# A change to a kernel

A Trainium2 kernel in Tile. Each change is traced through the code before it is run; then its result is given, and at the end why.

## The inputs

From the reference program:

~~~python
D_MODEL = 1024
BATCH = 1
SEQ = 512
DEPTH = 2
M_HEADS = 4
M_HEAD_DIM = 256
M_WIDTH = M_HEADS * M_HEAD_DIM
M_CHUNK = 128
CONV_WIDTH = 5
ATT_SLOTS = 8
ATT_HEAD_DIM = 64
ATT_PATTERNS = ((128, 1), (512, 4), (2048, 16))
N_PATTERNS = 3
ATT_HEADS = ATT_SLOTS * N_PATTERNS
ATT_WIDTH = ATT_HEADS * ATT_HEAD_DIM
ATT_OUT = ATT_SLOTS * ATT_HEAD_DIM
D_FF = -(-8 * D_MODEL // (3 * 256)) * 256
DN_ALPHA = (2 * DEPTH) ** 0.25
DN_BETA = (8 * DEPTH) ** -0.25
LN_EPS = 1e-5
NEG = -1e30
IN_SECTIONS = (2 * M_WIDTH, M_WIDTH, M_WIDTH, 4 * M_HEADS, 3 * ATT_WIDTH, 2 * D_MODEL)
N_IN = sum(IN_SECTIONS)
kernel_name = "hybrid_mlstm_dilated_alibi_deepnorm_adaln"
_drawn_inputs = setup_inputs
def setup_inputs(seed: int = 0) -> dict:
    key = jax.random.key(seed)
    ks = jax.random.split(key, 24)
    def nrm(k, shape, scale):
        return jax.random.normal(k, shape, jnp.float32) * scale
    f_bias = jnp.linspace(3.0, 6.0, M_HEADS, dtype=jnp.float32)
    b_gates = jnp.concatenate([
        nrm(ks[3], (DEPTH, M_HEADS), 0.1),
        f_bias + nrm(ks[4], (DEPTH, M_HEADS), 0.1),
        nrm(ks[5], (DEPTH, M_HEADS), 0.1),
        f_bias + nrm(ks[6], (DEPTH, M_HEADS), 0.1)], axis=-1)
    return {
        "x": nrm(ks[0], (BATCH, SEQ, D_MODEL), 1.0),
        "c": nrm(ks[1], (BATCH, D_MODEL), 1.0),
        "w_in": nrm(ks[2], (DEPTH, D_MODEL, N_IN), D_MODEL ** -0.5),
        "b_gates": b_gates,
        "conv_w": nrm(ks[7], (DEPTH, CONV_WIDTH, 2 * M_WIDTH), CONV_WIDTH ** -0.5),
        "conv_b": nrm(ks[8], (DEPTH, 2 * M_WIDTH), 0.02),
        "gn_w": 1.0 + nrm(ks[9], (DEPTH, M_WIDTH), 0.02),
        "w_a": nrm(ks[10], (DEPTH, M_WIDTH, D_MODEL), M_WIDTH ** -0.5),
        "w_b": nrm(ks[11], (DEPTH, ATT_OUT, D_MODEL), ATT_OUT ** -0.5),
        "w_out": nrm(ks[12], (DEPTH, D_MODEL, D_MODEL), DN_BETA * D_MODEL ** -0.5),
        "w_ada": nrm(ks[13], (DEPTH, D_MODEL, 6 * D_MODEL), 0.5 * D_MODEL ** -0.5),
        "b_ada": nrm(ks[14], (DEPTH, 6 * D_MODEL), 0.02),
        "ln1_g": 1.0 + nrm(ks[15], (DEPTH, D_MODEL), 0.02),
        "ln1_b": nrm(ks[16], (DEPTH, D_MODEL), 0.02),
        "w1": nrm(ks[17], (DEPTH, D_MODEL, D_FF), D_MODEL ** -0.5),
        "w3": nrm(ks[18], (DEPTH, D_MODEL, D_FF), D_MODEL ** -0.5),
        "w2": nrm(ks[19], (DEPTH, D_FF, D_MODEL), DN_BETA * D_FF ** -0.5),
        "ln2_g": 1.0 + nrm(ks[20], (DEPTH, D_MODEL), 0.02),
        "ln2_b": nrm(ks[21], (DEPTH, D_MODEL), 0.02),
    }
def setup_inputs(seed=0):
    import zlib
    import numpy as np
    out = dict(_drawn_inputs(seed))
    spreads = {}
    factors = {'conv_w': 6.289, 'conv_b': 200.0, 'gn_w': 55.25, 'b_ada': 5.943, 'w_b': 2.935}
    for name, (base, spread) in spreads.items():
        noise = np.random.default_rng([zlib.crc32(name.encode()), seed]).standard_normal(out[name].shape)
        drawn = base * np.exp(spread * noise) if base else spread * noise
        out[name] = __import__('jax').numpy.asarray(drawn.astype(out[name].dtype))
    for name, factor in factors.items():
        out[name] = (out[name] * factor).astype(out[name].dtype)
    return out
~~~

## The kernel

This version passes the check below. Parts that the changes do not touch are left out, as marked.

~~~python
import math
from contextlib import ExitStack
import numpy as np
import concourse.bass as bass
import concourse.tile as tile
from concourse import mybir
from concourse.masks import make_identity
from concourse._compat import with_exitstack
F32 = mybir.dt.float32
F32R = mybir.dt.float32r
AF = mybir.ActivationFunctionType
ALU = mybir.AluOpType
PSUM = bass.MemoryType.PSUM
P = 128
T = 512
D = 1024
KT = 8
NT = 4
MH = 4
NV = 258
DFF = 2816
FT = DFF // P
EPS = 1e-5
NEG = -1e30
RAW = 2
XS = 4
WA = 3
XD_ = 3
FIRST = tuple((f, 1) for f in range(KT))
NF = 1
NM = 8
AV = 'gS'
GORD = (0, 1, 2)
GP = ()
GQ = (0, 1)
MV = 'gA'
GC = 2
GA = 1
UL = 0
AR = 1
SD = ((0, 0, 0.5, 1, 1.5, 3, 3.5, 4, 4.5, 5, 5), (1, 1.5, 2, 2, 2.5, 4, 5.5, 6, 6.5, 7, 7))
SF = ((0, 0, 0.5, 1, 2, 3, 3), (1.5, 2.5, 3.5, 4, 5, 6, 6))
AQL = (3, 3, 4, 4, 5, 5, 6, 6)
AQS = (7.5, 7.5, 8, 8, 9, 9, 9, 9)
TT = 0
MID = 14
TAIL = 6
ENG = {mybir.EngineType.PE, mybir.EngineType.DVE, mybir.EngineType.Activation, mybir.EngineType.Pool}
QT = "ggnn"
OE = (1, 1)
OW = ((0, 2), (1, 0), (1, 2))
PF = (False, False)
BG = 1
POOL = ("wqk",)
WV = (1, 1)
SP = (1, 1)
HO = ((0, 0), (0, 1), (1, 0), (0, 2), (1, 1), (0, 3), (1, 2), (1, 3))
HALF = 4
NA = 2
Q = 18
VB = 5
COL_K = 1024
COL_V = 2048
COL_O = 3072
COL_G = 4096
COL_A = 4112
COL_BR = 8720
WIN = (0, 64, 192, 256)
@with_exitstack
def encoder(ctx: ExitStack, tc: tile.TileContext, a, depth):
    nc = tc.nc
    alpha = 4 ** 0.25
    V, S, G, Y = nc.vector, nc.scalar, nc.gpsimd, nc.sync
    mm = nc.tensor.matmul
    base = ctx.enter_context(tc.tile_pool(name="base", bufs=1))
    wpool = ctx.enter_context(tc.tile_pool(name="wpool", bufs=2))
    psum = ctx.enter_context(tc.tile_pool(name="psum", bufs=2, space=PSUM))
    dram = ctx.enter_context(tc.tile_pool(name="dram", bufs=1, space=bass.MemoryType.DRAM))
    def pool(stack, name, side=None):
        return stack.enter_context(tc.tile_pool(name=name, bufs=1, side=side, reuse_waits="tile"))
    def ps_tile(tag, name, shape=(P, T)):
        return psum.tile(list(shape), F32, tag=tag, name=name)
    def raw_tile(name):
        return wpool.tile([P, 2048], F32, tag="raw", name=name, bufs=RAW)
    def split(hi, lo, src, eng=None):
        S.copy(hi, src)
        (eng or V).tensor_tensor(lo, src, hi.bitcast(F32), op=ALU.subtract)
    def mm3(out, lh, ll, rh, rl, first, last):
        mm(out, lh, rh, start=first, stop=False)
        mm(out, lh, rl, start=False, stop=False)
        mm(out, ll, rh, start=False, stop=last)
    ident = base.tile([P, P], F32, name="ident")
    make_identity(nc, ident)
    ones = base.tile([P, 1], F32, name="ones")
    G.memset(ones[:], 1.0)
    mhalf = base.tile([P, 8], F32, name="mhalf")
    G.memset(mhalf[:], -0.5)
    qsc = base.tile([P, 4], F32, name="qsc")
    tri = base.tile([P, 2, P], F32, name="tri")
    sel = base.tile([P, 8, P], F32R, name="sel")
    def load_consts():
        Y.dma_start(tri[:], a["tri"].rearrange("d s t -> s d t"))
        t = raw_tile("selraw")
        Y.dma_start(t[:, :1024], a["sel"].rearrange("p j m -> p (j m)"))
        V.tensor_copy(sel[:].rearrange("p j m -> p (j m)"), t[:, :1024])
    def w_feature(src, ktiles, name, own=None, count=2, eng=None):
        n = src.shape[1]
        cols = 2048 // ktiles
        srcv = src.rearrange("(k p) n -> p k n", p=P)
        for c0 in range(0, n, cols):
            cw = min(cols, n - c0)
            raw = raw_tile(name)
            rv = raw[:, :ktiles * cw].rearrange("p (k n) -> p k n", k=ktiles)
            Y.dma_start(rv, srcv[:, :, c0:c0 + cw])
            for j in range(cw // P):
                r = rv[:, :, j * P:(j + 1) * P]
                if own is not None and c0 // P + j < count:
                    yield split_own(r, ktiles, own, eng)
                    continue
                wh = wpool.tile([P, ktiles, P], F32R, tag="wh", name=name + "h")
                wl = wpool.tile([P, ktiles, P], F32R, tag="wl", name=name + "l")
                split(wh[:], wl[:], r, G if name in POOL else V)
                yield [wh[:, k, :] for k in range(ktiles)], [wl[:, k, :] for k in range(ktiles)]
    def split_own(r, ktiles, own, eng):
        out = [], []
        for k in range(0, ktiles, 4):
            wh, wl = own(), own()
            split(wh[:], wl[:], r[:, k:k + 4, :], eng)
            for o, w in zip(out, (wh, wl)):
                o.extend(w[:, i, :] for i in range(4))
        return out
    def w_token(src, c0, cw, ktiles, name, own=None, own_k=(), early=False):
        srcv = src.rearrange("(k p) n -> p k n", p=P)
        per_raw = 2048 // cw
        per = 1024 // cw
        cuts = list(range(0, ktiles, per_raw)) + [ktiles]
        raws = []
        def load():
            i = len(raws)
            if i + 1 < len(cuts):
                k0, k1 = cuts[i], cuts[i + 1]
                raw = raw_tile(name)
                raws.append(raw[:, :(k1 - k0) * cw].rearrange("p (k n) -> p k n", n=cw))
                Y.dma_start(raws[i], srcv[:, k0:k1, c0:c0 + cw])
        if early:
            load()
        for i, (k0, k1) in enumerate(zip(cuts, cuts[1:])):
            load()
            rv = raws[i]
            for j in range(0, k1 - k0, per):
                m = min(per, k1 - k0 - j)
                if k0 + j in own_k:
                    for h in range(m):
                        wh, wl = own(), own()
                        split(wh[:], wl[:], rv[:, j + h, :])
                        yield wh[:], wl[:]
                else:
                    wh = wpool.tile([P, per, cw], F32R, tag="wh", name=name + "h")
                    wl = wpool.tile([P, per, cw], F32R, tag="wl", name=name + "l")
                    split(wh[:, :m], wl[:, :m], rv[:, j:j + m, :])
                    for h in range(m):
                        yield wh[:, h, :], wl[:, h, :]
    def gemm_f(w, rhs, ktiles, name, tag="g"):
        wh, wl = w
        ps = ps_tile(tag, name)
        bg_step()
        for k in range(ktiles):
            rh, rl = rhs[k]
            mm3(ps[:], wh[k], wl[k], rh, rl, k == 0, k == ktiles - 1)
        return ps
    def gemm_halves(ws, rhs, ktiles, names, tags, mid=None, at=0):
        pss = [ps_tile(t, n) for t, n in zip(tags, names)]
        n = 0
        for h in range(2):
            hs = slice(256 * h, 256 * h + 256)
            for ps, (wh, wl) in zip(pss, ws):
                for k in range(ktiles):
                    if mid and n == at:
                        mid()
                    n += 1
                    rh, rl = rhs[k]
                    mm3(ps[:, hs], wh[k], wl[k], rh[:, hs], rl[:, hs], k == 0, k == ktiles - 1)
        return pss
    def load_vecs(l):
        rows = wpool.tile([P, 2, P], F32, tag="vrows", name="vrows", bufs=1)
# ... lines 186 to 199 left out
        cols = base.tile([P, 2, P], F32, tag="vcols", name="vcols", bufs=2)
        V.tensor_copy(cols[:].rearrange("p a b -> p (a b)"), ps[:, 0:2 * P])
        bg = base.tile([P, 1], F32, tag="bg", name="bg", bufs=2)
# ... lines 203 to 205 left out
        gnh = base.tile([P, 8], F32, tag="gnh", name="gnh", bufs=2)
        V.tensor_scalar_mul(gnh[:], cols[:, 0, 96:104], 0.5)
        return dict(c=cols, bg=bg, gnh=gnh,
                    conv=lambda j, n: cols[:, 0, 16 * j + n:16 * j + n + 1],
                    convb=lambda n: cols[:, 0, 80 + n:81 + n],
                    ln1g=cols[:, 0, 104:112], ln1b=cols[:, 0, 112:120],
                    bada=cols[:, 1, 0:48], ln2g=cols[:, 1, 48:56], ln2b=cols[:, 1, 56:64])
    adarow = [[dram.tile([1, D], F32, name=f"adarow{l}_{i}") for i in range(2)] for l in range(depth)]
    hspill = [dram.tile([T, D], F32, name=f"hspill{i}") for i in range(2 * depth)]
    cact = base.tile([P, 8], F32, name="cact")
    def ada_acc(l, c0):
        raws = []
        def load(k):
            raws.append(wpool.tile([P, T], F32, tag="aw", name="aw", bufs=3))
            Y.dma_start(raws[k][:], a["w_ada"][l, k * P:(k + 1) * P, c0:c0 + T])
# ... lines 221 to 223 left out
        acc = wpool.tile([P, T], F32, tag="acc", name="acc", bufs=1)
        for k in range(KT):
# ... lines 226 to 228 left out
            if k == 0:
                V.tensor_scalar(acc[:], raws[k][:], c, None, op0=ALU.mult)
            else:
                V.scalar_tensor_tensor(acc[:], raws[k][:], c, acc[:], op0=ALU.mult, op1=ALU.add)
            yield acc
    def ada_cols(l, vec, sec, i, out):
        for acc in ada_acc(l, sec * D + i * T):
            yield
        yield
        ps = ps_tile("n", "adaps")
        for j in range(4):
            nc.tensor.transpose(ps[:, j * P:(j + 1) * P], acc[:, j * P:(j + 1) * P], ident[:])
        o = out[:, 4 * i:4 * i + 4]
        V.tensor_reduce(o, ps[:].rearrange("p (a b) -> p a b", a=4), mybir.AxisListType.X, ALU.add)
        V.tensor_tensor(o, o, vec["bada"][:, 8 * sec + 4 * i:8 * sec + 4 * i + 4], op=ALU.add)
    def ada_row(l, vec, sec, which, scale):
        col = base.tile([P, 8], F32, tag="acol", name="acol", bufs=1)
        for i in range(2):
            yield from ada_cols(l, vec, sec, i, col)
        yield
        V.tensor_scalar_mul(col[:], col[:], scale)
        ps = ps_tile("n", "adaps")
        nc.tensor.transpose(ps[0:8, 0:P], col[:], ident[:])
        row = wpool.tile([P, 2, P], F32, tag="vrows", name="arow", bufs=1)[0:8, 0, :]
        V.tensor_copy(row, ps[0:8, 0:P])
        (G, Y)[AR].dma_start(adarow[l][which].rearrange("o (n p) -> (o n) p", p=P), row)
    def affine_half(gc, bc, sc, sh, g, b, i):
        h = slice(4 * i, 4 * i + 4)
        if g is None:
            V.tensor_scalar_add(gc[:, h], sc[:, h], 1.0)
            V.tensor_copy(bc[:, h], sh[:, h])
        else:
            V.scalar_tensor_tensor(gc[:, h], sc[:, h], 1.0, g[:, h], op0=ALU.add, op1=ALU.mult)
            V.scalar_tensor_tensor(bc[:, h], sc[:, h], 1.0, b[:, h], op0=ALU.add, op1=ALU.mult)
            V.tensor_tensor(bc[:, h], bc[:, h], sh[:, h], op=ALU.add)
    def affine_cols():
        return [base.tile([P, 8], F32, tag=n, name=n, bufs=2) for n in ("gcol", "bcol", "scc", "shc")]
    def ada_affine(l, vec, sec_sh, sec_sc, g, b, aff):
        gc, bc, sc, sh = affine_cols()
        aff.append((gc, bc))
        for i in range(2):
            yield from ada_cols(l, vec, sec_sc, i, sc)
            yield from ada_cols(l, vec, sec_sh, i, sh)
            affine_half(gc, bc, sc, sh, g, b, i)
    background = []
    bg_rate = [1]
    def bg_step():
        for _ in range(bg_rate[0]):
            while background and next(background[0], "end") == "end":
                background.pop(0)
    def bg_finish():
        while background:
            bg_step()
    def ln_steps(lp, x, st, name, affine=None):
        stat = []
        def moments():
            mv = lp.tile([P, 2], F32, tag="mv", name=name + "mv", bufs=2)
            V.bn_aggr(mv[:], st[:])
            rs = lp.tile([P, 2], F32, tag="rs", name=name + "rs", bufs=2)
            V.tensor_scalar_add(rs[:, 0:1], mv[:, 1:2], EPS)
            G.tensor_tensor(rs[:, 1:2], rs[:, 0:1], mhalf[:, 0:1], op=ALU.pow)
            stat.extend((mv[:, 0:1], rs[:, 1:2]))
        def centre():
            V.scalar_tensor_tensor(x[:], x[:], stat[0], affine[0][:], op0=ALU.subtract, op1=ALU.mult)
        def scale():
            V.scalar_tensor_tensor(x[:], x[:], stat[1], affine[1][:], op0=ALU.mult, op1=ALU.add)
        def plain():
            V.tensor_scalar(x[:], x[:], stat[0], stat[1], op0=ALU.subtract, op1=ALU.mult)
        return [moments] + ([plain] if affine is None else [centre, scale])
    def to_u(lp, n, t, aff, u, name):
        gc, bc = aff[0]
        uh, ul = u
        sl = slice(t * P, (t + 1) * P)
        pss, uts = [], []
        def turn():
            for hf in range(2):
                ps = ps_tile("A" if hf == 0 else "S", name + "tp")
                for j in range(4):
                    f = 4 * hf + j
                    nc.tensor.transpose(ps[:, j * P:(j + 1) * P], n[:, f * P:(f + 1) * P], ident[:])
                pss.append(ps)
        def high(hf):
            ut = lp.tile([P, 4, P], F32, tag="ut", name=name + "ut", bufs=2)
            uts.append(ut)
            for j in range(4):
                f = 4 * hf + j
                S.activation(ut[:, j, :], pss[hf][:, j * P:(j + 1) * P], AF.Identity,
                             bias=bc[:, f:f + 1], scale=gc[:, f:f + 1])
            S.copy(uh[:, 4 * hf:4 * hf + 4, sl], ut[:])
        def low(hf):
            f = slice(4 * hf, 4 * hf + 4)
            V.tensor_tensor(ul[:, f, sl], uts[hf][:], uh[:, f, sl].bitcast(F32), op=ALU.subtract)
        return turn, high, low
    def u_tiles(name):
        uh = base.tile([P, KT, T], F32R, tag="uh", name=name + "h")
        ul = base.tile([P, KT, T], F32R, tag="ul", name=name + "l")
        return uh, ul
    def u_k(u):
        return [(u[0][:, k, :], u[1][:, k, :]) for k in range(KT)]
    def out_norm(act, ktiles, w, l, which, prev, todo, own, final, aff, u, hin, hout, keep, name, ahead, after, fslot=None):
        with ExitStack() as st:
            lp = pool(st, name + "L", side="right")
            xs = [lp.tile([P, D], F32, name=f"{name}x{t}") for t in range(NT)]
            rows = {}
            def row(key, src, q=Y):
                rows[key] = lp.tile([P, D], F32, tag="row" + key, name=name + key)
                q.dma_start(rows[key][:], src.partition_broadcast(P))
            def loads():
                row("g", adarow[l][which][0])
                if prev is not None:
                    row("s", prev[0])
                    row("b", prev[1])
                for t in range(NT):
                    x = xs[t]
                    Y.dma_start(x[:], hin[t * P:(t + 1) * P, :])
                    if prev is None:
                        V.tensor_scalar(x[:], x[:], mu0[t][:, 0:1], mu0[t][:, 3:4], op0=ALU.subtract, op1=ALU.mult)
                    elif t in todo:
                        G.tensor_tensor(x[:], x[:], rows["s"][:], op=ALU.mult)
                        G.tensor_tensor(x[:], x[:], rows["b"][:], op=ALU.add)
                if own is not None:
                    row("s", own[0], G)
                    row("b", own[1], G)
            sts = [lp.tile([P, 2, 6], F32, name=f"{name}st{t}") for t in range(NT)]
            def consume_steps(ps, t, hf):
                sl = slice(hf * T, (hf + 1) * T)
                tmp = []
                def gate():
                    tmp.append(lp.tile([P, T], F32, tag="tmp", name=name + "tmp", bufs=2))
                    V.tensor_tensor(tmp[0][:], ps[:], rows["g"][:, sl], op=ALU.mult)
                def add():
                    V.scalar_tensor_tensor(xs[t][:, sl], xs[t][:, sl], alpha, tmp[0][:], op0=ALU.mult, op1=ALU.add)
                def stats():
                    V.bn_stats(sts[t][:, hf, :], xs[t][:, sl])
                return [gate, add, stats]
            def consume(ps, t, hf):
                for fn in consume_steps(ps, t, hf):
                    fn()
            def part(acc, t, k, wh, wl, first=None, last=None):
                ah, al = act[k]
                ts = slice(t * P, (t + 1) * P)
                mm3(acc[:], ah[:, ts], al[:, ts], wh, wl, k == 0 if first is None else first,
                    k == ktiles - 1 if last is None else last)
            def norm_steps(t):
                steps = ln_steps(lp, xs[t], sts[t], name + "n", (rows["s"], rows["b"]) if final else None)
                if final:
                    steps.append(lambda: (G if t < 2 else Y).dma_start(hout[t * P:(t + 1) * P, :], xs[t][:]))
                return steps
            def norm(t):
                for fn in norm_steps(t):
                    fn()
            def consumed(ps, t):
                consume(ps, t, 1)
                norm(t)
            def store(t):
                if own is not None and t < 2:
                    G.tensor_tensor(xs[t][:], xs[t][:], rows["s"][:], op=ALU.mult)
                    G.tensor_tensor(xs[t][:], xs[t][:], rows["b"][:], op=ALU.add)
                (G if own is not None and t < 2 else S).dma_start(hout[t * P:(t + 1) * P, :], xs[t][:])
            def side_steps(y01):
                todo = []
                for t in range(2):
                    steps = consume_steps(y01[t], t, 1) + norm_steps(t)
                    if not final:
                        turn, high, low = to_u(lp, xs[t], t, aff, u, name + "n")
                        steps.extend([turn, step(high, 0), step(low, 0), step(high, 1), step(low, 1), step(store, t)])
                    todo.extend(zip((SF if final else SD)[t], steps))
                if not final:
                    for i, ats in enumerate((AQL, AQS)):
                        todo.extend((at, step(ahead, i, n)) for n, at in enumerate(ats))
                return todo
            def step(fn, *args):
                return lambda: fn(*args)
            def columns(ws, t, acc, first, todo=()):
                for i, wk_ in enumerate(ws):
                    for at, fn in todo:
                        if at == i:
                            fn()
                    part(acc, t, *wk_, first and i == 0, i == len(ws) - 1)
                for at, fn in todo:
                    if at >= len(ws):
                        fn()
            acc = [ps_tile(("A", "S")[t // 2], f"{name}y0{t}") for t in range(NT)]
            if keep:
                def oh():
                    return lp.tile([P, T], F32R, tag="oh", name=name + "o", bufs=8)
                w0 = w_token(w, 0, T, ktiles, name + "w", oh, range(4, ktiles))
                w1 = w_token(w, T, T, ktiles, name + "v", oh, range(4, ktiles), True)
                for k in range(4):
                    wk_ = next(w0)
                    for t in range(NT):
                        part(acc[t], t, k, *wk_)
                    if k == 1:
                        loads()
                ws0 = [(k, *next(w0)) for k in range(4, ktiles)]
                man = tc.manual_schedule(engines=ENG)
                man.__enter__()
                ws1 = [(k, *next(w1)) for k in range(4)]
                for t in range(NT):
                    columns(ws0, t, acc[t], False)
                    if t < 3:
                        consume(acc[t], t, 0)
                ws1 += [(k, *next(w1)) for k in range(4, ktiles)]
                consume(acc[3], 3, 0)
                ahead()
                ahead()
                group = range(NT)
            else:
                for k, wk_ in enumerate(w_token(w, 0, T, ktiles, name + "w")):
                    for t in range(NT):
                        part(acc[t], t, k, *wk_)
                    if k == 1:
                        loads()
                waiting = [step(consume, acc[t], t, 0) for t in range(NT)]
                group = (0, 1)
                acc = {t: ps_tile("g", f"{name}y1{t}") for t in group}
                kept = []
                for k, wk_ in enumerate(w_token(w, T, T, ktiles, name + "v")):
                    if k >= ktiles - 2:
                        kept.append((k, *wk_))
                    for t in group:
                        part(acc[t], t, k, *wk_)
                    if waiting and k % 2:
                        waiting.pop(0)()
                while waiting:
                    waiting.pop(0)()
                group = (2, 3)
                man = tc.manual_schedule(engines=ENG | {mybir.EngineType.SP})
                man.__enter__()
                y01 = acc
                acc = {t: ps_tile("n", f"{name}y1{t}") for t in group}
                heads = (ktiles - 2 - TAIL) // 2
                w1 = w_token(w, T, T, ktiles - 2, name + "v", fslot, range(2 * heads, ktiles - 6))
                pairs = [kept]
                def pull():
                    k = 2 * len(pairs) - 2
                    pairs.append([(k, *next(w1)), (k + 1, *next(w1))])
                todo = side_steps(y01)
                def side(at):
                    for when, fn in todo:
                        if when == at:
                            fn()
                for p in range(heads + 1):
                    side(p)
                    if len(pairs) <= (ktiles - 2) // 2:
                        pull()
                    for i, (k, wh, wl) in enumerate(pairs[p]):
                        for t in group:
                            part(acc[t], t, k, wh, wl, p + i == 0, False)
                    side(p + 0.5)
                while len(pairs) <= (ktiles - 2) // 2:
                    pull()
                side(heads + 1)
                ws1 = [x for p in pairs[heads + 1:] for x in p]
            if keep:
                acc = {t: ps_tile(("g", "n")[t // 2], f"{name}y1{t}") for t in group}
            prev_u = None
            for t in group:
                last_k = len(ws1)
                if prev_u is None or final:
                    columns(ws1, t, acc[t], keep)
                else:
                    columns(ws1, t, acc[t], keep, ((last_k - TT, prev_u[0]),))
                    prev_u[1](0)
                    prev_u[1](1)
                    store(t - 1)
                consumed(acc[t], t)
                if prev_u is not None and not final:
                    prev_u[2](0)
                    prev_u[2](1)
                if keep and t < NT - 1:
                    ahead()
                if not keep:
                    side(t + 7)
                prev_u = None if final else to_u(lp, xs[t], t, aff, u, name + "n")
            if not final:
                turn, high, low = prev_u
                def mid():
                    turn()
                    for hf in range(2):
                        high(hf)
                        low(hf)
                    store(NT - 1)
                after(mid)
            man.__exit__(None, None, None)
    crow = wpool.tile([P, T], F32, tag="aw", name="crow", bufs=3)
# ... lines 515 to 518 left out
    ccol = base.tile([P, 24], F32, name="ccol")
# ... lines 520 to 522 left out
    mu0 = [base.tile([P, 4], F32, name=f"mu0{t}") for t in range(NT)]
    first, first_k = [], {}
    with ExitStack() as st:
        lp = pool(st, "L0", side="right")
        xs = [lp.tile([P, D], F32, name=f"x0{t}") for t in range(NT)]
        nT = lp.tile([P, KT, T], F32, name="nT")
        gc, bc = affine_cols()[:2]
        def ada_load(f0, nf):
            raws = []
            for k0 in (0, 4):
                raw = lp.tile([P, 4, 2, NF * P], F32, tag="araw", name="araw", bufs=16 // NF // 2)
                for i, sec in enumerate((1, 0)):
                    c0 = sec * D + f0 * P
                    Y.dma_start(raw[:, :, i, 0:nf * P], a["w_ada"][0, k0 * P:(k0 + 4) * P, c0:c0 + nf * P]
                                .rearrange("(k p) n -> p k n", p=P))
                raws.append(raw)
            return raws
        def w_load(f0, nf):
            raw = raw_tile("wfirst")
            rv = raw[:, :nf * 6 * P].rearrange("p (k s n) -> p k s n", k=nf, s=6)
            src = a["w_in"][0][:, COL_A:COL_A + 3072].rearrange("(k p) (s n) -> p k s n", p=P, s=6)
            for k in range(nf):
                Y.dma_start(rv[:, k], src[:, f0 + k, :, 0:P])
            wh = lp.tile([P, NF, 6, P], F32R, tag="wqh", name="wqh", bufs=4 // NF)
            wl = lp.tile([P, NF, 6, P], F32R, tag="wql", name="wql", bufs=4 // NF)
            return wh, wl, rv
        def split_first(nf, wh, wl, rv):
            for k in range(nf):
                S.copy(wh[:, k], rv[:, k])
                G.tensor_tensor(wl[:, k], rv[:, k], wh[:, k].bitcast(F32), op=ALU.subtract)
        def mod_dve(nf, raws):
            accs = [lp.tile([P, 2, NF * P], F32, tag="acc", name="acc0", bufs=4) for _ in range(2)]
            for k in range(KT):
                w, c, s = raws[k // 4][:, k % 4, :, 0:nf * P], cact[:, k:k + 1], accs[k % 2][:, :, 0:nf * P]
                if k < 2:
                    V.tensor_scalar(s, w, c, None, op0=ALU.mult)
                else:
                    V.scalar_tensor_tensor(s, w, c, s, op0=ALU.mult, op1=ALU.add)
            V.tensor_tensor(accs[0][:], accs[0][:], accs[1][:], op=ALU.add)
            return accs[0]
        def mod_pe(f0, nf, acc):
            ps = ps_tile("n", "adaps")
            for i in range(2):
                for j in range(nf):
                    mm(ps[:, 2 * i + j:2 * i + j + 1], acc[:, i, j * P:(j + 1) * P], ones[:], start=True, stop=True)
            h = slice(f0, f0 + nf)
            V.scalar_tensor_tensor(gc[:, h], ps[:, 0:nf], 1.0, ccol[:, 16 + f0:16 + f0 + nf], op0=ALU.add, op1=ALU.add)
            V.tensor_tensor(bc[:, h], ps[:, 2:2 + nf], ccol[:, 8 + f0:8 + f0 + nf], op=ALU.add)
            for f in range(f0, f0 + nf):
                ut = lp.tile([P, T], F32, tag="ut", name="ut0", bufs=2)
                for d in (u[0][:, f, :], ut[:]):
                    S.activation(d, nT[:, f, :], AF.Identity, bias=bc[:, f:f + 1], scale=gc[:, f:f + 1])
                (G, V)[UL].tensor_tensor(u[1][:, f, :], ut[:], u[0][:, f, :].bitcast(F32), op=ALU.subtract)
        for t in range(NT):
            Y.dma_start(xs[t][:], a["x"][0, t * P:(t + 1) * P, :])
        raws = ada_load(*FIRST[0])
        wq = w_load(*FIRST[0])
        for t in range(NT):
            s6 = lp.tile([P, 2, 6], F32, name=f"s0{t}")
            for i in range(2):
                V.bn_stats(s6[:, i, :], xs[t][:, i * T:(i + 1) * T])
            V.bn_aggr(mu0[t][:, 0:2], s6[:])
            V.tensor_scalar_add(mu0[t][:, 2:3], mu0[t][:, 1:2], EPS)
            G.tensor_tensor(mu0[t][:, 3:4], mu0[t][:, 2:3], mhalf[:, 0:1], op=ALU.pow)
            if t < NA:
                nb = lp.tile([P, 1], F32, name=f"nb{t}")
                V.scalar_tensor_tensor(nb[:], mu0[t][:, 0:1], -1.0, mu0[t][:, 3:4], op0=ALU.mult, op1=ALU.mult)
                S.activation(xs[t][:], xs[t][:], AF.Identity, bias=nb[:], scale=mu0[t][:, 3:4])
            else:
                V.tensor_scalar(xs[t][:], xs[t][:], mu0[t][:, 0:1], mu0[t][:, 3:4], op0=ALU.subtract, op1=ALU.mult)
            for hf in range(2):
                ps = ps_tile("A" if hf == 0 else "S", "n0tp")
                for j in range(4):
                    f = 4 * hf + j
                    nc.tensor.transpose(ps[:, j * P:(j + 1) * P], xs[t][:, f * P:(f + 1) * P], ident[:])
                S.copy(nT[:, 4 * hf:4 * hf + 4, t * P:(t + 1) * P], ps[:].rearrange("p (a b) -> p a b", a=4))
        split_first(FIRST[0][1], *wq)
        mod_pe(*FIRST[0], mod_dve(FIRST[0][1], raws))
        first = [ps_tile(t, "first") for t in ("g", "g", "A", "A", "S", "S")]
        with tc.manual_schedule(engines=ENG):
            for f0 in range(KT):
                wh, wl, _ = wq
                if f0 + 1 < KT:
# ... lines 606 to 608 left out
                    split_first(1, *wq)
                steps = [(n, *o) for n in range(6) for o in ((wh, 0), (wl, 0))] + [(n, wh, 1) for n in range(6)]
                for i, (n, w, v) in enumerate(steps):
                    if i == NM and f0 + 1 < KT:
                        mod_pe(f0 + 1, 1, acc)
                    mm(first[n][:], w[:, 0, n, :], u[v][:, f0, :], start=f0 == 0 and i < 12 and w is wh,
                       stop=f0 == KT - 1 and v == 1)
    for l in range(depth):
# ... lines 617 to 620 left out
        X = pool(mix, f"X{l}")
        yst = ExitStack()
        YP = pool(yst, f"Y{l}")
        def slot(name, dt=F32):
            return X.tile([P, T], dt, tag="q", name=name, bufs=Q)
        roles = dict(xs="xs", dt="xs", gz="xs", ge="xs", glf="xs", gzero="xs", pt0="wa", ht="wa", gB="wa", gg="wa", gt="wa",
                     zp="zp", cy="cy", xd="xd")
        depths = dict(xs=XS, wa=WA, zp=2, cy=2, xd=XD_)
        def wk(name, shape=(P, T)):
            r = roles[name]
            return YP.tile(list(shape), F32, tag=r, name=name, bufs=depths[r])
        def gates(gt):
            ps = ps_tile("n", "gps")
            for j in range(NT):
                nc.tensor.transpose(ps[:, j * P:(j + 1) * P], gt[:, j * P:(j + 1) * P], ident[:])
            bg = vec["bg"]
# ... lines 637 to 641 left out
            e = wk("ge")
            V.scalar_tensor_tensor(e[64:128, :], f, -1.0, f, op0=ALU.mult, op1=ALU.max)
            S.activation(e[64:128, :], e[64:128, :], AF.Exp, scale=-1.0)
            S.activation(e[64:128, :], e[64:128, :], AF.Ln, bias=1.0)
            lf = wk("glf")
# ... lines 647 to 649 left out
            B = wk("gB")
            V.tensor_tensor_scan(B[0:64, :], lf[0:64, :], zero[0:64, :], 0.0, op0=ALU.add, op1=ALU.add)
            g = wk("gg")
            V.tensor_tensor(g[0:64, :], z[0:64, :], B[0:64, :], op=ALU.subtract)
            M = e
            V.tensor_tensor_scan(M[0:64, :], zero[0:64, :], g[0:64, :], NEG, op0=ALU.add, op1=ALU.max)
            R = lf
            V.tensor_tensor(B[0:64, :], B[0:64, :], M[0:64, :], op=ALU.add)
            S.activation(R[64:96, :], B[0:32, :], AF.Exp, scale=-1.0)
            S.activation(R[96:128, :], B[32:64, ::-1], AF.Exp, scale=-1.0)
            V.tensor_copy(R[0:32, :], g[0:32, :])
            V.tensor_copy(R[32:64, :], g[32:64, ::-1])
# ... lines 662 to 664 left out
            mhl = YP.tile([P, T], F32R, name="mhl")
            V.tensor_copy(mhl[0:64, :], mt[0:64, :])
            V.tensor_tensor(mhl[64:128, :], mt[0:64, :], mhl[0:64, :].bitcast(F32), op=ALU.subtract)
            gc = YP.tile([P, NT, P], F32, name="gcols")
            def columns():
                pt = ps_tile("n", "gpt")
                for j in range(NT):
                    nc.tensor.transpose(pt[:, j * P:(j + 1) * P], R[:, j * P:(j + 1) * P], ident[:])
                V.tensor_copy(gc[:].rearrange("p a b -> p (a b)"), pt[:])
            return mhl, gc, columns
        hg = [X.tile([P, 2, T], F32, tag="hg", name=f"bias{i}", bufs=4) for i in range(2)]
        def bias_tile(i):
            return hg[i // 2][:, i % 2, :]
        oT = {}
        def att_qk(sp, given=None):
            q, k = {}, {}
            for g in GORD:
# ... lines 682 to 684 left out
                if g:
                    q[g] = slot(f"q{g}")
                    S.activation(q[g][:].rearrange("p (a r i) -> p a r i", a=4, r=4), src, AF.Copy,
                                 scale=qsc[:, sp:sp + 1])
                    continue
                t = slot("q0")
                S.activation(t[:].rearrange("p (a r i) -> p a r i", a=4, r=4), src, AF.Copy, scale=qsc[:, sp:sp + 1])
                q[0] = [YP.tile([P, T + d], F32R, tag=n, name="qs", bufs=2) for n, d in (("cy", 0), ("zp", 4))]
                for s in range(2):
                    own, oth = slice(64 * s, 64 * s + 64), slice(64 - 64 * s, 128 - 64 * s)
                    S.copy(q[0][s][own, 0:T], t[own, :])
                    V.tensor_tensor(q[0][s][oth, 0:T], t[own, :], q[0][s][own, 0:T].bitcast(F32), op=ALU.subtract)
            for g in GORD:
                c0 = COL_A + 1536 + g * 512 + sp * P
                ps = given[3 + g] if given and given[3 + g] else gemm_f((first_k.pop(g, None) if given else None) or next(w_feature(w_in[:, c0:c0 + P], KT, "wak")), uk, KT, "ak")
                if g:
                    k[g] = slot(f"k{g}")
# ... lines 702 to 704 left out
                kl = YP.tile([P, T], F32R, tag="xd", name="kl", bufs=XD_)
                for s in range(2):
                    own, oth = slice(64 * s, 64 * s + 64), slice(64 - 64 * s, 128 - 64 * s)
                    S.copy(kk[s][own, :], ps[own, :])
                    S.copy(kk[s][oth, :], ps[own, :])
# ... lines 710 to 712 left out
        def own_weights(src, gated):
# ... lines 714 to 716 left out
            if gated:
                graw = wpool.tile([P, T], F32, tag="aw", name="graw", bufs=3)[:, 0:P].rearrange("p (k n) -> p k n", k=KT)
                Y.dma_start(graw, w_in[:, COL_G:COL_G + 16].rearrange("(k p) n -> p k n", p=P))
            n = 272 if gated else 256
            for j in (0, 4):
                wh = YP.tile([P, 4, 272], F32R, tag="p5", name="gvh", bufs=4)
                wl = YP.tile([P, 4, 272], F32R, tag="p5", name="gvl", bufs=4)
# ... lines 724 to 728 left out
        def gated_weights():
            c0 = COL_A + 3072
            return list(own_weights(w_in[:, c0:c0 + 256], True))
# ... lines 732 to 741 left out
        if l == 0:
            aff = []
            background.append(ada_row(l, vec, 2, 0, 0.5))
            background.append(ada_affine(l, vec, 3, 4, vec["ln1g"], vec["ln1b"], aff))
        else:
            aff = aff_next
        def att_v(hf):
            v, gate = {}, []
            for g in range(3):
# ... lines 751 to 757 left out
                else:
# ... lines 759 to 762 left out
                    if hf == 0 and g == GA:
                        gate.extend(gates(gt))
                t = YP.tile([P, 4, NV], F32, tag="v", name=f"av{g}", bufs=VB)
                for i0 in (0, 2):
# ... lines 767 to 783 left out
                if gated:
                    gate.append(gt)
            wt = YP.tile([P, 4, NV], F32, tag="v", name="avw", bufs=VB)
            for i in range(3):
# ... lines 788 to 790 left out
        def att_core(pr_, q, k, v, wt):
            sp = pr_ % 2
            if True:
                oacc = ps_tile("n", "oacc")
                mm(oacc[:], zst[:], uk[0][0], start=True, stop=True)
                pt12 = [YP.tile([P, NT, 2, P], F32, tag="p5", name=f"pt12{s}", bufs=4) for s in range(2)]
                for ti in range(NT):
                    pt0s = []
                    for s in range(2):
                        h = pr_ * 2 + s
                        ch = 2.0 ** (-h / 3.0)
                        pr = slice(64 * s, 64 * s + 64)
                        sc = ps_tile("A", "sc")
                        w0 = WIN[ti]
# ... lines 805 to 807 left out
                        for g in (1, 2):
                            for r in range(4):
                                mm(sc[32 * r:32 * r + 32, 128 * (g + 1):128 * (g + 2)],
                                   q[g][pr, ti * P + 32 * r:ti * P + 32 * r + 32],
                                   k[g][pr, r * P:(r + 1) * P], start=True, stop=True,
                                   tile_position=(64 * s, 32 * r))
                        x = wk("xs")
                        sm = YP.tile([P, 4], F32, tag="sm", name="sm", bufs=8)
                        V.tensor_tensor_reduce(x[:], sc[:], bias_tile(ti), 1.0, -3e38, ALU.add, ALU.max, sm[:, 0:1])
                        V.tensor_scalar_mul(sm[:, 1:2], sm[:, 0:1], -ch)
                        S.activation(x[:], x[:], AF.Exp, bias=sm[:, 1:2], scale=ch, accum_out=sm[:, 2:3])
                        V.reciprocal(sm[:, 3:4], sm[:, 2:3])
                        V.tensor_scalar_mul(x[:], x[:], sm[:, 3:4])
# ... lines 821 to 825 left out
                        V.tensor_copy(pt12[s][:, ti].rearrange("p a b -> p (a b)"), tp[:, 256:512])
                        pt0s.append(pt0)
                    for b in range(2):
                        off = WIN[ti] // 64 + 2 * b
# ... lines 830 to 848 left out
        zst = YP.tile([P, P], F32R, name="zst")
# ... lines 850 to 867 left out
        def head_gemm(h, out):
            qk = []
            for sec in range(2):
                src = w_in[:, sec * COL_K + h * 256:sec * COL_K + h * 256 + 256]
                for d, w in enumerate(w_feature(src, KT, "wqk")):
# ... lines 873 to 878 left out
                    y = wk("cy")
                    S.activation(y[:], zp[:, 0:T], AF.Identity, bias=vec["convb"](n), scale=vec["conv"](0, n))
                    for j in range(1, 5):
                        V.scalar_tensor_tensor(y[:], zp[:, j:j + T], vec["conv"](j, n), y[:], op0=ALU.mult, op1=ALU.add)
                    S.activation(zp[:, 0:T], y[:], AF.Tanh, scale=0.5)
                    V.scalar_tensor_tensor(y[:], zp[:, 0:T], 1.0, y[:], op0=ALU.add, op1=ALU.mult)
                    th, tl = slot("qkh", F32R), slot("qkl", F32R)
                    split(th[:], tl[:], y[:], G if n % 2 in GQ else V)
                    qk.append((th, tl))
                    yield
            vh = YP.tile([P, 4, NV], F32R, tag="v", name="vh", bufs=VB)
            vl = YP.tile([P, 4, NV], F32R, tag="v", name="vl", bufs=VB)
# ... lines 891 to 906 left out
            so = X.tile([P, 2, T], F32, tag="hg", name=f"so{h}", bufs=4)
            for d, w in enumerate(w_feature(w_in[:, COL_O + h * 256:COL_O + h * 256 + 256], KT, "wo")):
                ps = gemm_f(w, uk, KT, "o")
                S.activation(so[:, d, :], ps[:], AF.Tanh, scale=0.5)
                gn = vec["gnh"][:, 2 * h + d:2 * h + d + 1]
                S.activation(so[:, d, :], so[:, d, :], AF.Identity, bias=gn, scale=gn)
                yield
            out.extend((qk, vh, vl, so))
        def head_scores(h, qk):
            A, XD = [], []
            for dr in range(2):
# ... lines 918 to 920 left out
                V.tensor_tensor(xd[:].rearrange("p (a b) -> p a b", a=4), ps[:].rearrange("p (a b) -> p a b", a=4),
                                tri[:, dr, :].unsqueeze(1).to_broadcast([P, 4, P]), op=ALU.add)
                A.append(ps)
                XD.append(xd)
            PT = [[YP.tile([P, 1280], F32R, tag="p5", name="pt", bufs=4) for _ in range(2)] for _ in range(2)]
            off = [[0, 512, 896, 1152], [0, 128, 384, 768]]
            for i in range(4):
                ps = ps_tile("S", "smx")
                ks = slice(i * P, (i + 1) * P)
                for d in range(2):
                    mm3(ps[:], qk[2 + d][0][:, ks], qk[2 + d][1][:, ks], qk[d][0][:], qk[d][1][:], d == 0, d == 1)
                for dr in range(2):
# ... lines 933 to 940 left out
                    V.scalar_tensor_tensor(dt[:, lo:hi], ps[:, lo:hi], 1.0 / 64.0, dt[:, lo:hi],
                                           op0=ALU.mult, op1=ALU.mult)
                    o0 = off[dr][i]
                    split(PT[dr][0][:, o0:o0 + hi - lo], PT[dr][1][:, o0:o0 + hi - lo], dt[:, lo:hi],
                          G if (i, dr) in GP else V)
            return PT, off
        def head_out(h, PT, off, vh, vl, so):
            hts = {}
            def numerator(j):
# ... lines 950 to 956 left out
                dn = YP.tile([P, 8], F32, tag="dn", name="dn", bufs=4)
# ... lines 958 to 964 left out
                ht = wk("ht")
                S.activation(ht[:, 256:512], pn[0][:, 0:256], AF.Copy, scale=dn[:, 0:1])
                V.scalar_tensor_tensor(ht[:, 0:256], pn[1][:, 0:256], dn[:, 1:2], ht[:, 256:512],
                                       op0=ALU.mult, op1=ALU.add)
                s6 = YP.tile([P, 6], F32, tag="hs6", name="hs6", bufs=2)
                V.bn_stats(s6[:], ht[:, 0:256])
                V.bn_aggr(dn[:, 4:6], s6[:])
                V.tensor_scalar_add(dn[:, 6:7], dn[:, 5:6], EPS)
                G.tensor_tensor(dn[:, 7:8], dn[:, 6:7], mhalf[:, 0:1], op=ALU.pow)
                V.tensor_scalar(ht[:, 256:512], ht[:, 0:256], dn[:, 4:5], dn[:, 7:8], op0=ALU.subtract, op1=ALU.mult)
                hts[j] = ht
            def output(j):
                ht = hts[j]
                tp = ps_tile("S", "htp")
                for d in range(2):
                    nc.tensor.transpose(tp[:, d * P:(d + 1) * P], ht[:, 256 + d * P:256 + (d + 1) * P], ident[:])
                js = slice(j * P, (j + 1) * P)
                V.tensor_tensor(so[:, :, js], tp[:, 0:256].rearrange("p (a b) -> p a b", a=2), so[:, :, js], op=ALU.mult)
# ... lines 983 to 985 left out
        def weave(main, side, lead, rate):
            n = 0
            while next(main, "end") != "end":
                n += 1
                for _ in range(rate if n >= lead else 0):
                    next(side, None)
            for _ in side:
                pass
# ... lines 994 to 1008 left out
        def branch_b(i):
            pg = gemm_f(next(brw), uk, KT, "gb")
            t = slot(f"mb{i}")
            S.activation(t[:], pg[:], AF.Tanh, scale=0.5)
            py = gemm_f(next(wb), [(oT[k][0][:], oT[k][1][:]) for k in range(4)], 4, "yb")
            V.scalar_tensor_tensor(t[:], t[:], 1.0, py[:], op0=ALU.add, op1=ALU.mult)
            mb.append(t)
        def branches_b():
            for i in range(KT):
                branch_b(i)
                yield
# ... lines 1020 to 1022 left out
        PW = pool(pst, f"PW{l}", side="right")
        hgl = []
        for h in range(MH):
            for d in range(2):
                th, tl = (PW.tile([P, T], F32R, tag="hgw", name=n, bufs=16) for n in ("hgh", "hgl"))
# ... lines 1028 to 1030 left out
        Z = pool(zst_, f"Z{l}", side="right")
# ... lines 1032 to 1034 left out
        for i in range(KT):
# ... lines 1036 to 1041 left out
            th = Z.tile([P, T], F32R, name=f"mh{i}")
            tl = Z.tile([P, T], F32R, name=f"ml{i}")
# ... lines 1044 to 1048 left out
        def hgw():
            return PW.tile([P, 4, P], F32R, tag="hgw", name="zw", bufs=16)
# ... lines 1051 to 1053 left out
        def ahead():
            if len(quad) < 4:
                quad.append(next((w1, w3)[len(quad) // 2]))
        def after(mid):
            zs.extend(gemm_halves([quad[i] for i in (0, 2, 1, 3)], u_k(u), KT, ("z1", "z3") * 2, "ggnn", mid, MID))
            third.extend((next(w1), next(w3)))
# ... lines 1060 to 1065 left out
        F = pool(fst, f"F{l}")
# ... lines 1067 to 1072 left out
        for i in range(FT):
# ... lines 1074 to 1085 left out
            t = F.tile([P, T], F32, tag="sl", name="sl", bufs=1)
# ... lines 1087 to 1090 left out
            th, tl = (F.tile([P, T], F32R, tag="f", name=n, bufs=2 * FT) for n in ("fh", "fl"))
# ... lines 1092 to 1098 left out
        hout = a["out"][0] if last else hspill[2 * l + 2]
        own = (a["ln2_g"][l], a["ln2_b"][l])
        first_w, first, first_k, aq_raw = [], [], {}, []
        def fslot():
            return F.tile([P, T], F32R, tag="f", name="fw", bufs=2 * FT)
        def ahead_next(part, n):
            if part == 0:
                c0 = COL_A + 512 * (n // 2)
                raw = F.tile([P, T], F32, tag="f", name="aqraw", bufs=2 * FT)[:].rearrange("p (k n) -> p k n", k=4)
# ... lines 1108 to 1117 left out
        def after_next(mid):
            first.extend(gemm_halves(first_w, u_k(u), KT, ("aq",) * 4, "ggnn", mid, MID))
            for g in GORD[1:]:
                c0 = COL_A + 1536 + g * 512
                first_k[g] = next(w_feature(a["w_in"][l + 1][:, c0:c0 + P], KT, "wak"))
# ... lines 1123 to 1152 left out
_INS = ["x", "c", "w_in", "b_gates", "conv_w", "conv_b", "gn_w", "w_a", "w_b", "w_out", "w_ada", "b_ada",
        "ln1_g", "ln1_b", "w1", "w3", "w2", "ln2_g", "ln2_b"]
def kernel(**inputs):
# ... lines 1156 to 1161 left out
    for name, v in given.items():
        arrays["in_" + name] = v
        aps[name] = nc.dram_tensor("in_" + name, v.shape, mybir.dt.from_np(v.dtype), kind="ExternalInput").ap()
    aps["out"] = nc.dram_tensor("out", (1, T, D), F32, kind="ExternalOutput").ap()
# ... lines 1166 to 1170 left out
~~~

## The check

Each version is built for the chip and then run in the instruction-level simulator with its race detector on. The run must end, and the outputs must be finite and agree with the reference within bounds. A version can fail by a data race, a semaphore race, a deadlock, NaN or inf, wrong values, a read of memory that it has not written, or a refusal by the build. The simulator fills memory that was never written with NaN and refuses most reads of bytes that still belong to an earlier tile. Tile gives a tile its slot at its first write; tiles of one tag take their slots in the order in which the code first writes them, while other ready work may be reordered; a deadlock over slots is found when the kernel is built.

## Change 1, to the kernel above

~~~diff
--- before.py
+++ after.py
@@ -45,6 +45,7 @@
 TT = 0
 MID = 14
 TAIL = 6
+LTAIL = 12
 ENG = {mybir.EngineType.PE, mybir.EngineType.DVE, mybir.EngineType.Activation, mybir.EngineType.Pool}
 QT = "ggnn"
 OE = (1, 1)
@@ -457,7 +458,7 @@
                 man.__enter__()
                 y01 = acc
                 acc = {t: ps_tile("n", f"{name}y1{t}") for t in group}
-                heads = (ktiles - 2 - TAIL) // 2
+                heads = (ktiles - 2 - (LTAIL if final else TAIL)) // 2
                 w1 = w_token(w, T, T, ktiles - 2, name + "v", fslot, range(2 * heads, ktiles - 6))
                 pairs = [kept]
                 def pull():
~~~

### Trace

1. The diff.
- Hunk 1 adds the constant `LTAIL = 12`.
- Hunk 2 changes `heads` in the `keep`-false branch of `out_norm` when `final` is true. It touches `range(heads + 1)`, `own_k = range(2 * heads, ktiles - 6)`, the `pairs` indices, `side(...)` times, tags "wh"/"wl" (`wpool`, bufs 2), "raw" (`RAW` 2), "f" (`2 * FT` = 44 slots) and PSUM tag "n".

2. Numbers. The call site is left out; `fslot` sits in the FFN part, so `ktiles` is taken as `FT` = 2816/128 = 22. Non-final: heads = (20-6)//2 = 7, unchanged. Final: (20-12)//2 = 4, before 7. `own_k` becomes 8..15, before 14..15. `w1` covers k 0..19 with cw = 512: `per_raw` 4, `per` 2, cuts 0,4,...,20. `pairs[0]` is `kept` (k 20, 21); `pairs[n]` holds k 2n-2 and 2n-1.

3. Is every k accumulated once? The loop p = 0..4 consumes pairs 0..4: k 20, 21, 0..7, with start only at `p + i == 0`. `ws1 = pairs[5:]` gives k 8..19, 12 entries. `columns(ws1, t, acc[t], keep)` has first False and stop at the last entry. The total is 10+12 = 22. `acc[2]` and `acc[3]` take the two "n" slots, in separate banks. The sum is complete.

4. Are side steps dropped? `side(at)` fires on `when == at`. `SF` for t=0 is (0,0,0.5,1,2,3,3), for t=1 (1.5,2.5,3.5,4,5,6,6). Final steps number seven: gate, add, stats, moments, centre, scale, DMA to `hout`. With heads = 4 the loop calls side at 0, 0.5, ..., 4, 4.5. Then `side(heads + 1)` is side(5). In the group loop, `side(t + 7)` gives side(9) and side(10) for t = 2, 3. No call has at = 6.

5. Check against the passing code. With heads = 7 the calls ran 0..7.5, then 8, 9, 10, covering 6. So the old schedule issued all steps, and the new one omits the two t=1 entries at 6: `scale` and the store `(G if t < 2 else Y).dma_start(hout[t * P:(t + 1) * P, :], xs[t][:])`. For t=0 all times are at most 3 and fire. Step 5 (`centre`) fires once, not twice.

6. Does another line write rows 128..255 of `hout`? `store(t)` is reached only through `side_steps` under `if not final`, in the non-final `columns` branch, and in `mid`. `consumed` runs `norm(t)` only for the group (2, 3). With `hout = a["out"][0] if last`, output rows 128..255 are never written. The argument `final` is at the unseen call, but `SF` and the direct `hout` store match the last layer.

7. Does slot use fail earlier, at the build? Tags "wh"/"wl" with two slots: at p, `pull()` makes `pairs[p+1]` before `pairs[p]` is consumed, so two are live. p=0: kept plus pair 1. p=3: pull pair 4 (k 6, 7, wpool) while pair 3 is unconsumed; pair 2 is released. p=4: pull pair 5 (k 8, 9), j start 8 in `own_k`, so "f" tiles. The while loop pulls pairs 6..8 (k 10..15, own), then pairs 9, 10 (k 16..19, wpool). These need pairs 3 and 4 released, both consumed in the loop. Closed.

8. Tag "f": own tiles number 8 k × 2 = 16, before 4. The 44 slots hold `fh`/`fl` for 22 k. An activation tile k is released after group (2, 3) has read it. By the loop end, k 20, 21, 0..7 are consumed: 10 k × 2 = 20 tiles free. At p=4, pair 5 needs 4 slots; k 20, 21, 0..5 are done, 16 free. All 16 needed fit in 20, provided slots come from the free pool. If rotation were strict, k 0..7 give exactly 16 slots, and the first four are k 0, 1. Either way it fits. `sl` has its own tag. No cycle appears.

9. Tag "raw": `load()` at the start of chunk i loads raw i, whose slot was raw i-2, freed by splits issued earlier. Splits precede in ACT and DVE order. PE work for pairs ≤ 4 precedes `columns`. No wait points backward.

10. PSUM "g": `y01[1]` is read by gate at 1.5, which fires. `rows["b"]` is still read by t = 0, 2, 3. No tile is left written-before-read in the wrong order, and no on-chip read meets unwritten bytes.

11. Weighing. No build fault or deadlock follows. The certain fault is the dropped store of token tile 1. No kernel instruction reads these DRAM rows; never-written memory is filled with NaN, so the output is forecast to hold NaN in rows 128..255. A lesser possibility is a slot deadlock from unseen "f" users, or a zero-filled output giving wrong values.

Verdict before the run: it produces NaN or inf (chance of passing: 3 in 100).

### Result

The version produced NaN or inf.

~~~text
output 0 (1, 512, 1024): relative error nan (under 2e-2 is asked for); farthest at (0, 128, 0): nan for -0.22841985523700714; 131072 of 524288 elements are not finite
~~~

## Trying a fix

Steps 4 to 6 found it: the 131072 elements are 128 rows of 1024, starting at (0, 128, 0), the tile whose `scale` and store at 6 never fire. `SF` must name times the four-head schedule visits; moving both to 5 keeps `LTAIL` and their order after `centre`.

~~~diff
--- before.py
+++ after.py
@@ -40,5 +40,5 @@
 AR = 1
 SD = ((0, 0, 0.5, 1, 1.5, 3, 3.5, 4, 4.5, 5, 5), (1, 1.5, 2, 2, 2.5, 4, 5.5, 6, 6.5, 7, 7))
-SF = ((0, 0, 0.5, 1, 2, 3, 3), (1.5, 2.5, 3.5, 4, 5, 6, 6))
+SF = ((0, 0, 0.5, 1, 2, 3, 3), (1.5, 2.5, 3.5, 4, 5, 5, 5))
 AQL = (3, 3, 4, 4, 5, 5, 6, 6)
 AQS = (7.5, 7.5, 8, 8, 9, 9, 9, 9)
~~~

`side(heads + 1)` is `side(5)` with four heads, so `centre`, `scale` and the store run once each, in list order, and all 14 final steps fire. They need no new slot and no matmul result, and precede the next uses of the two `mv` and `rs` slots. The failing run already built and ended with only this tile wrong. What remains is a race at the two steps that the failing run dropped, which seems unlikely. Chance of passing: 95 in 100.

The patched version passed the check.

The run confirms the patch cures the fault and that `SF` was the only line to mend; it was not run on a chip. `LTAIL` stays; what goes is the one pair of k, `pairs[5]`, whose matmuls stood between `centre` and `scale`. The first message, with its relative error of nan, judged no finite value; that only this tile was wrong is borne out by the patched run, which passed. `side` still drops unmatched times, so another `TAIL` would need `SD`, `AQL` and `AQS` checked.

## Why change 1 failed

The deciding rule comes from the code: `side(at)` issues a step only `if when == at`, so a time that is never called is dropped silently. Before the change the seven heads protected the two entries at 6, since the loop itself reached that time; with five heads `side(heads + 1)` would still have been `side(6)`. A chip would be harmed too: no instruction writes those rows, so they would keep whatever the buffer held (not run).

The trace in hindsight. Step 4 decided it by listing the `side` calls for `heads` = 4, and steps 5 and 6 tied the gap to the missing rows; these hold. Step 2 (`ktiles` = 22), step 6 (the value of `final`) and step 8 (other users of tag "f") rested on left-out lines. The first run settles both doubts of step 11: the build found no slot deadlock, and the unwritten output read as NaN, not zero. The patched version passed with `LTAIL` at 12, which bears out the slot counts of steps 7 to 9 as far as the check can.

To carry over. When a change shortens a loop that fires deferred steps by exact match on a time, list the times still called and check each entry of the schedule table against them. Check above all the entry that carries the output store.
